# A change to a kernel

A Trainium2 kernel in Tile. Each change is traced through the code before it is run; then its result is given, and at the end why.

## The inputs

From the reference program:

~~~python
D_MODEL = 2048
BATCH = 1
SEQ = 512
DEPTH = 2
HEAD_DIM = 64
MIX_WIDTH = D_MODEL // 4
BRANCH_W = MIX_WIDTH // 2
N_HEADS = BRANCH_W // HEAD_DIM
N_IN_PARTS = 8
ROPE_THETA = 10000.0
DIL_PAIRS = ((128, 1), (512, 4), (2048, 16))
DIL_STEPS = 128
MOBA_BLOCK = 256
MOBA_TOPK = 3
DIFF_HEAD_DIM = HEAD_DIM // 2
Q_BLOCK = 128
RMS_EPS = 1e-6
N_ODD = DEPTH // 2
kernel_name = "hybrid_dilated_moba_diff_stickbreak"
_drawn_inputs = setup_inputs
def setup_inputs(seed: int = 0) -> dict:
    key = jax.random.key(seed)
    ks = jax.random.split(key, 8)
    x = jax.random.normal(ks[0], (BATCH, SEQ, D_MODEL), jnp.float32)
    norm_g = 1.0 + 0.02 * jax.random.normal(ks[1], (DEPTH, D_MODEL), jnp.float32)
    w_in = jax.random.normal(ks[2], (DEPTH, D_MODEL, N_IN_PARTS * BRANCH_W), jnp.float32) * D_MODEL ** -0.5
    w_out = jax.random.normal(ks[3], (DEPTH, MIX_WIDTH, D_MODEL), jnp.float32) * MIX_WIDTH ** -0.5
    diff_lam = 0.1 * jax.random.normal(ks[4], (N_ODD, 4, DIFF_HEAD_DIM), jnp.float32)
    diff_subln_g = 1.0 + 0.02 * jax.random.normal(ks[5], (N_ODD, HEAD_DIM), jnp.float32)
    final_norm_g = 1.0 + 0.02 * jax.random.normal(ks[6], (D_MODEL,), jnp.float32)
    return {"x": x, "norm_g": norm_g, "w_in": w_in, "w_out": w_out,
            "diff_lam": diff_lam, "diff_subln_g": diff_subln_g,
            "final_norm_g": final_norm_g}
def setup_inputs(seed=0):
    import zlib
    import numpy as np
    out = dict(_drawn_inputs(seed))
    spreads = {}
    factors = {'norm_g': 3.974, 'diff_lam': 5.062, 'diff_subln_g': 89.246, 'final_norm_g': 21.604}
    for name, (base, spread) in spreads.items():
        noise = np.random.default_rng([zlib.crc32(name.encode()), seed]).standard_normal(out[name].shape)
        drawn = base * np.exp(spread * noise) if base else spread * noise
        out[name] = __import__('jax').numpy.asarray(drawn.astype(out[name].dtype))
    for name, factor in factors.items():
        out[name] = (out[name] * factor).astype(out[name].dtype)
    return out
~~~

## The kernel

This version passes the check below.

~~~python
import math
from contextlib import ExitStack
import numpy as np
import ml_dtypes
import concourse.bass as bass
import concourse.tile as tile
import concourse.bacc as bacc
from concourse import mybir
from concourse.bass_utils import run_bass_kernel_spmd
F32 = mybir.dt.float32
F32R = mybir.dt.float32r
BF = mybir.dt.bfloat16
I32 = mybir.dt.int32
AF = mybir.ActivationFunctionType
OP = mybir.AluOpType
S = 512
D = 2048
KT = D // 128
NT = S // 128
HD = 64
EPS = 1e-6
NEG = -1e30
LAMBDA_INIT = 0.8 - 0.6 * math.exp(-0.3)
SWAP16 = [(i + 16) % 32 for i in range(32)]
OFF = [0, 512, 896, 1152]
WID = [512, 384, 256, 128]
QOFF = [0, 128, 384, 768]
UNITS = 40
KEEP = 2 * UNITS - 6
TW = 384
ORDER = [[(0, 0), (0, 1), (1, 0), (1, 1)], [(1, 0), (0, 0), (0, 1), (1, 1)]]
GATES = [[0, 1, 2, 3], [2, 0, 1, 3]]
POOL_SPLITS = set([4, 5, 7, 9, 10, 15, 17, 18, 19, 20, 21, 23, 24, 25, 26, 27, 30, 32, 33, 36, 42, 44, 46, 50, 52, 54, 56, 60, 62, 63, 65, 67, 70, 73, 74, 78, 79, 91, 93, 94, 95, 103, 104, 105, 107, 108, 114, 115, 116, 117, 118, 119, 120, 121, 122, 123, 127, 131, 133, 134, 136, 137, 140, 141, 142, 143, 147, 151, 157, 158, 160])
PRE = [2, 5]
LEAD = [0, 16]
WARM = 8
SCHED = [
    dict(
        c=[65, 129, 194, 266, 350, 419, 498, 516, 585, 646, 712, 768],
        k=[126, 133, 283, 313, 388, 435, 544, 582],
        h=[
            [174, 212, 231, 297],
            [227, 303, 324, 332],
            [330, 370, 386, 430],
            [399, 432, 511, 515],
            [468, 565, 583, 632],
            [517, 645, 662, 690],
            [604, 694, 710, 714],
            [645, 737, 757, 771],
        ],
        n=[[], []],
        y=[608, 719, 736, 996],
        g=[605, 671, 714, 769],
        e=[0, 2, 1, 0],
        s=[7, 33, 55],
    ),
    dict(
        c=[99, 133, 238, 257, 582, 642, 709, 797, 836, 933, 961, 1026],
        k=[114, 140, 245, 266, 598, 659, 792, 826],
        h=[
            [163, 194, 208, 525, 537, 543],
            [263, 336, 339, 546, 595, 598],
            [366, 391, 449, 605, 622, 660],
            [405, 424, 433, 666, 673, 676],
            [703, 713, 713, 767, 776, 805],
            [742, 769, 783, 810, 825, 830],
            [834, 857, 866, 894, 908, 972],
            [912, 942, 959, 978, 999, 1027],
        ],
        n=[[681, 694, 771], [841, 868, 902]],
        y=[995, 1011, 1016, 1568],
        g=[907, 991, 985, 1501],
        e=[3, 1, 0, 0],
        s=[45, 66, 82],
    ),
]
class Body:
    def __init__(self, ctx, tc, a):
        self.tc = tc
        self.nc = tc.nc
        self.a = a
        pool = lambda n, b, **k: ctx.enter_context(tc.tile_pool(name=n, bufs=b, **k))
        self.cp = pool("consts", 1)
        self.hp = pool("h", 1)
        self.wp = pool("w", 3)
        self.ap = pool("attn", 1)
        self.sp = pool("small", 4)
        self.ps = pool("ps", 1, space=bass.MemoryType.PSUM)
        self.dp = pool("spill", 1, space=bass.MemoryType.DRAM)
        self.raw = {}
        self.whi = {}
        self.wlo = {}
        self.nload = 0
        self.nsplit = 0
        self.gh = 0
    def bank(self, tag, name):
        n = {"acc": 2, "s": 3, "t": 2, "o": 1}[tag]
        return self.ps.tile([128, 512], F32, tag=tag, bufs=n, name=name)
    def consts(self):
        nc, a, cp = self.nc, self.a, self.cp
        def load(n, dt=F32, eng=None):
            t = cp.tile(list(a[n].shape), dt, name=n)
            (eng or nc.sync).dma_start(t, a[n])
            return t
        self.ident = load("ident")
        self.mask_a = load("mask_a", BF)
        self.cnt_a = load("cnt_a", BF)
        self.mask_c = load("mask_c", BF)
        self.negd = load("negd", BF)
        self.identb = load("identb", BF)
        self.blk = load("blk")
        self.ones = cp.tile([128, 1], F32, name="ones")
        nc.vector.memset(self.ones, 1.0)
        self.eps = cp.tile([128, 1], F32, name="eps")
        nc.vector.memset(self.eps, EPS)
        self.sg = load("sg")
        self.dlam = load("dlam")
    def const_work(self):
        nc, cp, dl = self.nc, self.cp, self.dlam
        pr = cp.tile([128, 2, 32], F32, name="lam_pr")
        sm = cp.tile([128, 2], F32, name="lam_sm")
        for i in range(2):
            nc.vector.scalar_tensor_tensor(pr[:, i], dl[:, 2 * i], 1.0, dl[:, 2 * i + 1],
                                           op0=OP.mult, op1=OP.mult, accum_out=sm[:, i:i + 1])
        ex = cp.tile([128, 2], F32, name="lam_ex")
        nc.scalar.activation(ex, sm, AF.Exp)
        self.neglam = cp.tile([128, 1], F32, name="neglam")
        nc.vector.tensor_tensor(self.neglam, ex[:, 1:2], ex[:, 0:1], op=OP.subtract)
        nc.vector.tensor_scalar(self.neglam, self.neglam, -LAMBDA_INIT, None, op0=OP.add)
        self.sgc = cp.tile([128, 1], F32, name="sgc")
        nc.vector.tensor_scalar(self.sgc, self.sg, 1.0 - LAMBDA_INIT, None, op0=OP.mult)
    def load_unit(self, part=0):
        u = self.nload
        if u >= 2 * UNITS:
            return
        if part == 2:
            self.nc.sync.dma_start(self.raw[0][:, 512:], self.a["w"][0][:, 512:])
            self.nload += 1
            return
        if part == 1:
            self.raw[0] = self.wp.tile([128, 1024], F32, tag="raw", bufs=3, name="raw")
            self.nc.sync.dma_start(self.raw[0][:, :512], self.a["w"][0][:, :512])
            return
        self.nload += 1
        t = self.wp.tile([128, 1024], F32, tag="raw", bufs=3, name="raw")
        self.nc.sync.dma_start(t, self.a["w"][u])
        self.raw[u] = t
    def split_half(self):
        u, half = divmod(self.nsplit, 2)
        if u >= 2 * UNITS:
            return
        self.nsplit += 1
        if u >= KEEP:
            if u == KEEP and half == 0:
                self.WH = self.hp.tile([128, 6, 1024], F32R, tag="HH", name="wkh")
                self.WL = self.hp.tile([128, 6, 1024], F32R, tag="HL", name="wkl")
            self.whi[u], self.wlo[u] = self.WH[:, u - KEEP], self.WL[:, u - KEEP]
        elif half == 0:
            self.whi[u] = self.wp.tile([128, 1024], F32R, tag="whi", bufs=2, name="whi")
            self.wlo[u] = self.wp.tile([128, 1024], F32R, tag="wlo", bufs=2, name="wlo")
        w = slice(512 * half, 512 * half + 512)
        t, h, l = self.raw[u][:, w], self.whi[u][:, w], self.wlo[u][:, w]
        self.nc.scalar.activation(h, t, AF.Copy)
        eng = self.nc.gpsimd if self.nsplit in POOL_SPLITS else self.nc.vector
        eng.tensor_tensor(l, t, h.bitcast(F32), op=OP.subtract)
    def tick(self, lead=2):
        while self.nload < min(self.gh // 2 + 4, 2 * UNITS):
            self.load_unit()
        while self.nsplit < min(self.gh + 1 + lead, 4 * UNITS):
            self.split_half()
        self.gh += 1
    def mm3(self, out, lh, ll, rh, rl, first, last):
        mm = self.nc.tensor.matmul
        mm(out, lhsT=lh, rhs=rh, start=first, stop=False)
        mm(out, lhsT=lh, rhs=rl, start=False, stop=False)
        mm(out, lhsT=ll, rhs=rh, start=False, stop=last)
    def rstd(self, ss, n, mul, add=None, eng=None):
        nc = self.nc
        eng = eng or nc.vector
        t = lambda nm, dt=F32: self.sp.tile([128, n], dt, name=nm, tag=f"{nm}{n}", bufs=2)
        v, b, y, nv, q = t("rs_v"), t("rs_b", I32), t("rs_y", I32), t("rs_n"), t("rs_q")
        if add is None:
            nc.vector.tensor_scalar(v, ss, mul, EPS, op0=OP.mult, op1=OP.add)
        else:
            nc.vector.scalar_tensor_tensor(v, ss, mul, add, op0=OP.mult, op1=OP.add)
        nc.vector.tensor_scalar(b, v.bitcast(I32), 1, None, op0=OP.logical_shift_right)
        nc.vector.tensor_scalar(y, b, -1.0, float(0x5F3759DF), op0=OP.mult, op1=OP.add)
        eng.tensor_scalar(nv, v, -0.5, None, op0=OP.mult)
        yf = y.bitcast(F32)
        r = self.sp.tile([128, n], F32, name="rs_r", tag=f"rs_r{n}", bufs=2)
        for i in range(3):
            eng.tensor_tensor(q, yf, yf, op=OP.mult)
            eng.tensor_tensor(q, q, nv, op=OP.mult)
            if eng is nc.vector:
                eng.scalar_tensor_tensor(r, q, 1.5, yf, op0=OP.add, op1=OP.mult)
            else:
                eng.tensor_scalar(q, q, 1.5, None, op0=OP.add)
                eng.tensor_tensor(r, q, yf, op=OP.mult)
            yf = r
        return r
    def rstd_exp(self, v, n):
        nc = self.nc
        t = lambda nm: self.sp.tile([128, n], F32, name=nm, tag=f"{nm}{n}", bufs=2)
        ln, y, nv, q, r = t("re_l"), t("re_y"), t("re_n"), t("re_q"), t("re_r")
        nc.scalar.activation(ln, v, AF.Ln)
        nc.vector.tensor_scalar(nv, v, -0.5, None, op0=OP.mult)
        nc.scalar.activation(y, ln, AF.Exp, scale=-0.5)
        nc.vector.tensor_tensor(q, y, y, op=OP.mult)
        nc.vector.tensor_tensor(q, q, nv, op=OP.mult)
        nc.vector.scalar_tensor_tensor(r, q, 1.5, y, op0=OP.add, op1=OP.mult)
        return r
    def new_h(self, l):
        self.HH = self.hp.tile([128, KT, S], F32R, tag="HH", name=f"hh{l}")
        self.HL = self.hp.tile([128, KT, S], F32R, tag="HL", name=f"hl{l}")
        if l:
            self.ss = self.ap.tile([128, S], F32, tag="ss", name=f"ss{l}")
    def make_h(self, x, l, kt, square=True, g=None):
        nc = self.nc
        if g is None:
            g = self.g[:, l, kt:kt + 1]
            nc.scalar.activation(self.HH[:, kt], x, AF.Copy, scale=g)
        else:
            nc.vector.tensor_scalar(self.HH[:, kt], x, g, None, op0=OP.mult)
        nc.vector.scalar_tensor_tensor(self.HL[:, kt], x, g, self.HH[:, kt].bitcast(F32),
                                       op0=OP.mult, op1=OP.subtract)
        if square:
            self.square(x, kt)
    def square(self, x, kt, w=S):
        nc = self.nc
        sq, ss = self.tmp("sq")[:, :w], self.ss[:, :w]
        nc.scalar.activation(sq, x, AF.Square)
        if kt == 0:
            nc.gpsimd.tensor_copy(ss, sq)
        else:
            nc.gpsimd.tensor_tensor(ss, ss, sq, op=OP.add)
    def load_x(self, src, kt, tag=None):
        if tag:
            x = self.ap.tile([128, 1280], F32, tag=tag, bufs=4, name="xr")[:, :S]
        else:
            x = self.tmp("xr")
        self.nc.sync.dma_start(x, src[kt])
        return x
    def stats(self, n=NT):
        p = self.bank("o", "ssp")
        for t in range(n):
            self.nc.tensor.matmul(p[:, t:t + 1], lhsT=self.ss[:, 128 * t:128 * t + 128], rhs=self.ones,
                                  start=True, stop=True)
        self.rcol = self.rstd(p[:, :n], n, 1.0 / D)
    def nat_squares(self, kt):
        nc = self.nc
        if kt == 0:
            self.ssn = self.sp.tile([128, NT, 2], F32, name="ssn0", tag="ssn0", bufs=1)
            self.xn = {}
        j = kt - 3
        if 0 <= j < 8:
            t = self.ap.tile([128, 1280], F32, tag="prob", bufs=4, name="xnat")[:, :1024]
            nc.sync.dma_start(t, self.a["xnat"][j // 2, :, 1024 * (j % 2):1024 * (j % 2) + 1024])
            self.xn[j] = t
        j = kt - 5
        if 0 <= j < 8:
            t = self.xn.pop(j)
            nc.scalar.activation(t, t, AF.Square, accum_out=self.ssn[:, j // 2, j % 2:j % 2 + 1])
    def nat_stats0(self):
        s = self.sp.tile([128, NT], F32, name="ssum0", tag="ssum0", bufs=1)
        self.nc.vector.tensor_tensor(s, self.ssn[:, :, 0], self.ssn[:, :, 1], op=OP.add)
        self.rcol = self.rstd(s, NT, 1.0 / D)
    def replicate(self, n=NT):
        p = self.bank("t", "rep")
        for t in range(n):
            self.nc.tensor.transpose(p[:, 128 * t:128 * t + 128],
                                     self.rcol[:, t:t + 1].to_broadcast([128, 128]), self.ident)
        self.Rp = p[:, :128 * n]
        self.R = self.ap.tile([128, S], F32, tag="R", bufs=1, name="R")
        self.nc.scalar.activation(self.R[:, :128 * n], p[:, :128 * n], AF.Copy)
    def tables(self, l):
        nc = self.nc
        t = self.ap.tile([128, 2, S], F32, tag="rope", name="rope")
        nc.sync.dma_start(t, self.a["rope"][l])
        self.cosr, self.sinr = t[:, 0], t[:, 1]
        nc.vector.tensor_tensor(self.cosr, self.cosr, self.R, op=OP.mult)
        nc.vector.tensor_tensor(self.sinr, self.sinr, self.R, op=OP.mult)
    def v_slot(self, u, half, kt, t):
        h, l = self.whi[u], self.wlo[u]
        w = slice(512 * half, 512 * half + 512)
        ts = slice(128 * t, 128 * t + 128)
        self.mm3(self.vps[t], self.HH[:, kt, ts], self.HL[:, kt, ts], h[:, w], l[:, w],
                 kt == 0, kt == KT - 1)
    def v_unit_half(self, u, half, kt):
        h, l = self.whi[u], self.wlo[u]
        w = slice(512 * half, 512 * half + 512)
        if u == 0 and half == 0:
            for x, y in ((self.HH, h), (self.HL, h), (self.HH, l)):
                for t in range(NT):
                    self.nc.tensor.matmul(self.vps[t], lhsT=x[:, kt, 128 * t:128 * t + 128], rhs=y[:, w],
                                          start=x is self.HH and y is h, stop=False)
            return
        for t in range(NT):
            ts = slice(128 * t, 128 * t + 128)
            self.mm3(self.vps[t], self.HH[:, kt, ts], self.HL[:, kt, ts], h[:, w], l[:, w],
                     kt == 0, kt == KT - 1)
    def v_evac(self, t):
        nc = self.nc
        if t == 0:
            self.V = self.ap.tile([128, NT, 8, 2, HD], F32R, tag="V", name="V")
        src = self.vps[t].rearrange("p (h d) -> p h d", d=HD)
        r = self.rcol[:, t:t + 1]
        nc.scalar.activation(self.V[:, t, :, 0], src, AF.Copy, scale=r)
        nc.vector.scalar_tensor_tensor(self.V[:, t, :, 1], src, r, self.V[:, t, :, 0].bitcast(F32),
                                       op0=OP.mult, op1=OP.subtract)
    def tmp(self, name):
        return self.ap.tile([128, S], F32, tag="tmp", bufs=7, name=name)
    def rope(self, acc, l):
        nc = self.nc
        c, s, h = self.tmp("rc"), self.tmp("rs"), self.tmp("rh")
        nc.vector.tensor_tensor(s, acc, self.sinr, op=OP.mult)
        nc.vector.tensor_tensor(c, acc, self.cosr, op=OP.mult)
        nc.vector.stream_shuffle(h, s, SWAP16)
        (nc.vector if l else nc.gpsimd).tensor_tensor(c, c, h, op=OP.add)
        return c
    def stack2(self, st, src, two):
        nc = self.nc
        for i in range(2):
            p = slice(64 * i, 64 * i + 64)
            o = slice(64 - 64 * i, 128 - 64 * i)
            if two:
                a, b = 2 * i, 2 * i + 1
                nc.scalar.activation(st[p, a], src[p], AF.Copy)
                nc.vector.tensor_tensor(st[p, b], src[p], st[p, a].bitcast(F32), op=OP.subtract)
                nc.gpsimd.dma_start(st[o, a], st[p, b])
                nc.gpsimd.dma_start(st[o, b], st[p, a])
            else:
                a = 4 + i
                nc.scalar.activation(st[p, a], src[p], AF.Copy)
                nc.vector.tensor_tensor(st[o, a], src[p], st[p, a].bitcast(F32), op=OP.subtract)
    def stack4(self, st, src, key):
        nc = self.nc
        z = 4 * key
        hi, lo = self.tmp("hi"), self.tmp("lo")
        sf = st.bitcast(F32)
        nc.scalar.activation(hi.bitcast(F32R), src, AF.Copy)
        nc.vector.tensor_tensor(lo.bitcast(F32R), src, hi, op=OP.subtract)
        for i in range(4):
            p = slice(32 * i, 32 * i + 32)
            nc.sync.dma_start(sf[0:32, z + i], hi[p])
            nc.gpsimd.dma_start(sf[32:64, z + i], lo[p])
        if key:
            nc.gpsimd.dma_start(sf[64:96, z:z + 4], sf[32:64, z:z + 4])
            nc.gpsimd.dma_start(sf[96:128, z:z + 4], sf[0:32, z:z + 4])
        else:
            nc.gpsimd.dma_start(sf[64:128, z:z + 4], sf[0:64, z:z + 4])
    def softmax(self, prob, m, den, sm, qk, mask, scale, counts):
        nc = self.nc
        b01, b2, b3 = (self.bank("s", f"s{i}") for i in range(3))
        place = {0: b01[:, 0:128], 1: b01[:, 128:384], 2: b2[:, :384], 3: b3}
        for t in (3, 2, 0, 1):
            qk(place[t], t)
        for t in (3, 2, 0, 1):
            n = 128 * (t + 1)
            p = prob[:, QOFF[t]:QOFF[t] + n]
            nc.vector.tensor_tensor_reduce(p, place[t], mask[:, 512 - n:], -scale, 3e38,
                                           OP.add, OP.min, m[:, t:t + 1])
            kw = {} if counts else dict(accum_out=den[:, t:t + 1])
            nc.scalar.activation(p, p, AF.Exp, bias=m[:, t:t + 1], scale=-1.0, **kw)
        if counts:
            for t in (3, 2, 0, 1):
                n = 128 * (t + 1)
                p = prob[:, QOFF[t]:QOFF[t] + n]
                nc.vector.scalar_tensor_tensor(p, p, 1.0, self.cnt_a[:, 512 - n:], op0=OP.mult, op1=OP.mult,
                                               accum_out=den[:, t:t + 1])
    def cols(self, name):
        t = self.sp.tile([128, 4], F32, name=name, tag=name)
        return t
    def ab_head(self, br, h, Q, mask, counts):
        nc = self.nc
        st = {}
        i = h % 2
        def qk(out, t):
            n = 128 * (t + 1)
            for arr in range(2):
                nc.tensor.matmul(out, lhsT=Q()[:, 2 * i + arr, 128 * t:128 * t + 128], rhs=Q()[:, 4 + i, :n],
                                 start=arr == 0, stop=arr == 1)
        def s1():
            prob = st["p"] = self.ap.tile([128, 1280], F32, tag="prob", bufs=4, name="prob")
            m, den = self.cols("m"), self.cols("den")
            self.softmax(prob, m, den, None, qk, mask, 0.125, counts)
            nc.vector.reciprocal(den, den)
            for t in (3, 2, 1, 0):
                p = prob[:, QOFF[t]:QOFF[t] + 128 * (t + 1)]
                nc.vector.tensor_scalar(p, p, den[:, t:t + 1], None, op0=OP.mult)
        steps = [s1] + self.tail_steps(st, 4 * br + h)
        return steps
    def scratch(self, lead, i, name):
        if not lead:
            return self.ap.tile([128, 1280], F32, tag="prob", bufs=4, name=name)
        if i == 0:
            self.scr = self.ap.tile([128, 2, 1280], F32, tag="pt", bufs=1, name="scr")
        return self.scr[:, i]
    def c_head(self, h, Q, lead=False):
        nc = self.nc
        st = {}
        def sub(j):
            i = (2 * h + j) % 4
            def qk(out, t):
                n = 128 * (t + 1)
                nc.tensor.matmul(out, lhsT=Q()[:, i, 128 * t:128 * t + 128], rhs=Q()[:, 4 + i, :n],
                                 start=True, stop=True)
            if j:
                prob = st["p1"] = self.scratch(lead, h % 2, "prob1")
            else:
                prob = st["p"] = self.ap.tile([128, 1280], F32, tag="prob", bufs=4, name="prob")
            if j == 0:
                if h % 2 == 0:
                    self.den[h // 2] = self.sp.tile([128, 4, 2], F32, name="den2", tag="den2")
                st["d0"] = den = self.den[h // 2][:, :, h % 2]
            else:
                st["d1"] = den = self.cols("den")
            self.softmax(prob, self.cols("m"), den, None, qk, self.mask_c, 1.0 / math.sqrt(32.0), False)
        def comb():
            p0, p1, d0, d1 = st["p"], st["p1"], st["d0"], st["d1"]
            nc.vector.reciprocal(d1, d1)
            nc.vector.scalar_tensor_tensor(d1, d1, self.neglam[:, 0:1], d0, op0=OP.mult, op1=OP.mult)
            for t in (3, 2, 1, 0):
                s = slice(QOFF[t], QOFF[t] + 128 * (t + 1))
                nc.vector.scalar_tensor_tensor(p0[:, s], p1[:, s], d1[:, t:t + 1], p0[:, s],
                                               op0=OP.mult, op1=OP.add)
        return [lambda: sub(0), lambda: sub(1), comb] + self.tail_steps(st, h)
    def new_pt(self, st):
        t = self.ap.tile([128, 2, 1280], F32R, tag="pt", bufs=1, name="pt")
        st["h"], st["l"] = t[:, 0], t[:, 1]
    def tail_steps(self, st, vh):
        nc = self.nc
        def tr(c, bank, col):
            for t in range(c, NT):
                nc.tensor.transpose(bank[:, col + 128 * (t - c):col + 128 * (t - c) + 128],
                                    st["p"][:, QOFF[t] + 128 * c:QOFF[t] + 128 * c + 128], self.ident)
        def evac(src, o, w):
            h, l = st["h"][:, o:o + w], st["l"][:, o:o + w]
            nc.scalar.activation(h, src, AF.Copy)
            nc.vector.tensor_tensor(l, src, h.bitcast(F32), op=OP.subtract)
        def t1():
            self.new_pt(st)
            for c in range(2):
                b = self.bank("t", "pt")
                tr(c, b, 0)
                evac(b[:, :WID[c]], OFF[c], WID[c])
        def t2():
            b = self.bank("t", "pt")
            tr(2, b, 0)
            tr(3, b, 256)
            evac(b[:, :384], OFF[2], 384)
        return [t1, t2, lambda: self.pv(st, vh)]
    def pv(self, st, vh):
        nc = self.nc
        b = self.bank("o", "ops")
        for c in range(NT):
            for k in "hl":
                nc.tensor.matmul(b[:, 128 * c:], lhsT=self.V[:, c, vh], rhs=st[k][:, OFF[c]:OFF[c] + WID[c]],
                                 start=c == 0 and k == "h", stop=c == NT - 1 and k == "l")
        i = vh % 2
        if i == 0:
            self.O[vh // 2] = self.ap.tile([128, S], F32, tag="opair", bufs=4, name="opair")
        o = self.O[vh // 2]
        p = slice(64 * i, 64 * i + 64)
        q = slice(64 - 64 * i, 128 - 64 * i)
        t = self.tmp("ot")
        nc.scalar.activation(t[p], b[q], AF.Copy)
        nc.vector.tensor_tensor(o[p], b[p], t[p], op=OP.add)
    def d_head(self, h, Q, lead=False):
        nc = self.nc
        st = {}
        i = h % 2
        def d1():
            b01, b2, b3 = (self.bank("s", f"z{k}") for k in range(3))
            z = st["z"] = {0: b01[:, 0:128], 1: b01[:, 128:384], 2: b2[:, :384], 3: b3}
            e = st["e"] = self.ap.tile([128, 1280], F32, tag="prob", bufs=4, name="spe")
            for t in (3, 2, 0, 1):
                for arr in range(2):
                    nc.tensor.matmul(z[t], lhsT=Q()[:, 2 * i + arr, 128 * t:128 * t + 128],
                                     rhs=Q()[:, 4 + i, :128 * (t + 1)], start=arr == 0, stop=False)
                nc.tensor.matmul(z[t][:, 128 * t:], lhsT=self.identb, rhs=self.negd, start=False, stop=True)
            groups = [(b3, slice(768, 1280)), (b2[:, :384], slice(384, 768)), (b01[:, :384], slice(0, 384))]
            st["g"] = groups
            re = st["r"] = self.scratch(lead, i, "spr")
            for zz, w in groups:
                nc.scalar.activation(e[:, w], zz, AF.Abs)
            for zz, w in groups:
                nc.scalar.activation(re[:, w], zz, AF.Relu)
            for zz, w in groups:
                nc.scalar.activation(e[:, w], e[:, w], AF.Exp, scale=-1.0)
            for zz, w in groups:
                nc.scalar.activation(e[:, w], e[:, w], AF.Ln, bias=1.0)
        def d3(ts):
            e, z, re = st["e"], st["z"], st["r"]
            st["p"] = e
            for t in ts:
                n = 128 * (t + 1)
                ew = e[:, QOFF[t]:QOFF[t] + n]
                nc.vector.tensor_tensor_scan(ew[:, ::-1], re[:, QOFF[t]:QOFF[t] + n][:, ::-1], ew[:, ::-1], 0.0,
                                             op0=OP.add, op1=OP.add)
                nc.vector.tensor_tensor(ew, z[t], ew, op=OP.subtract)
                nc.scalar.activation(ew, ew, AF.Exp)
        return [d1, lambda: d3((3, 2)), lambda: d3((1, 0))] + self.tail_steps(st, 4 + h)
    def gate(self, acc, pr):
        nc = self.nc
        g = self.tmp("gr")
        nc.vector.scalar_tensor_tensor(g, acc, 0.5, self.R, op0=OP.mult, op1=OP.mult)
        self.G[pr] = g
    def silu(self, pr):
        nc = self.nc
        g, t = self.G[pr], self.tmp("gt")
        nc.scalar.activation(t, g, AF.Tanh)
        nc.vector.scalar_tensor_tensor(g, t, 1.0, g, op0=OP.add, op1=OP.mult)
    def y_pair(self, pr, e):
        nc = self.nc
        y = self.tmp("y")
        (nc.gpsimd if e & 2 else nc.vector).tensor_tensor(y, self.O[pr], self.G[pr], op=OP.mult)
        nc.scalar.activation(self.YH[:, pr], y, AF.Copy)
        (nc.gpsimd if e & 1 else nc.vector).tensor_tensor(self.YL[:, pr], y, self.YH[:, pr].bitcast(F32),
                                                          op=OP.subtract)
    def subln(self, pr):
        nc = self.nc
        st = {}
        def sq():
            st["sq"] = self.tmp("osq")
            nc.scalar.activation(st["sq"], self.O[pr], AF.Square)
        def ms():
            p = self.bank("os"[pr], "msp")
            for t in range(NT):
                nc.tensor.matmul(p[:, 2 * t:2 * t + 2], lhsT=st["sq"][:, 128 * t:128 * t + 128], rhs=self.blk,
                                 start=True, stop=True)
            den = self.den[pr].rearrange("p a b -> p (a b)")
            d2 = self.sp.tile([128, 8], F32, name="d2", tag="d2", bufs=2)
            nc.vector.scalar_tensor_tensor(d2, den, EPS, den, op0=OP.mult, op1=OP.mult)
            v = self.sp.tile([128, 8], F32, name="msv", tag="msv", bufs=2)
            nc.vector.scalar_tensor_tensor(v, p[:, :2 * NT], 1.0 / HD, d2, op0=OP.mult, op1=OP.add)
            r = self.rstd_exp(v, 2 * NT)
            st["rb"] = self.tmp("rb").rearrange("p (a b) -> p a b", b=HD)
            nc.vector.tensor_copy(st["rb"], r.unsqueeze(2).to_broadcast([128, 8, HD]))
        def rep():
            p = self.bank("os"[pr], "msr")
            for t in range(NT):
                nc.tensor.transpose(p[:, 128 * t:128 * t + 128],
                                    st["rb"][:, 2 * t:2 * t + 2].rearrange("p a b -> p (a b)"), self.ident)
            o = self.O[pr]
            nc.vector.scalar_tensor_tensor(o, p, self.sgc[:, 0:1], o, op0=OP.mult, op1=OP.mult)
        return [sq, ms, rep]
    def open_proj(self, l, xsrc, tw):
        self.pl, self.pw, self.px = l, tw, xsrc
        self.xs, self.accs = {}, {}
    def get_x(self, k):
        if k < KT:
            self.xs[k] = self.load_x(self.px, k, "prob" if self.pl else None)
    def open_dc(self, dc):
        self.tick()
        if dc == 0:
            for k in range(3):
                self.get_x(k)
        self.accs[dc] = self.bank("acc" if dc < 2 or dc >= PRE[self.pl] else "s", "oacc")[:, :self.pw]
    def part(self, dc, j):
        u, k = self.pl * UNITS + 32 + dc // 2, dc % 2
        h = self.whi[u].rearrange("p (k e d) -> p k e d", k=2, e=4)[:, k]
        lo = self.wlo[u].rearrange("p (k e d) -> p k e d", k=2, e=4)[:, k]
        e = GATES[self.pl][j]
        self.mm3(self.accs[dc], h[:, e], lo[:, e], self.YH[:, e, :self.pw], self.YL[:, e, :self.pw],
                 j == 0, j == 3)
    def outproj(self, evac):
        for dc in range(KT):
            self.get_x(dc + 3)
            if dc < PRE[self.pl]:
                self.part(dc, 3)
            else:
                self.open_dc(dc)
                for j in range(4):
                    self.part(dc, j)
            evac(dc, self.accs.pop(dc), self.xs.pop(dc))
    def last(self):
        nc = self.nc
        xa = self.ap.tile([128, 10, TW], F32, tag="V", name="x2a")
        xb = self.ap.tile([128, 6, TW], F32, tag="pt", bufs=1, name="x2b")
        X = [xa[:, i] if i < 10 else xb[:, i - 10] for i in range(KT)]
        nat = self.ap.tile([128, 2, D], F32, tag="st", bufs=2, name="nat")
        xn, gr = nat[:, 0], nat[:, 1]
        self.ss = self.ap.tile([128, S], F32, tag="ss", name="ssf")
        ssn = self.sp.tile([128, 5], F32, name="ssn", tag="ssn", bufs=1)
        tb = {}
        def after(dc):
            if dc < KT - 1:
                self.square(X[dc], dc, TW)
            else:
                sq = self.tmp("sq")
                nc.scalar.activation(sq[:, :TW], X[dc], AF.Square)
            nc.scalar.activation(X[dc], X[dc], AF.Copy, scale=self.g[:, 2, dc:dc + 1])
            return sq if dc == KT - 1 else None
        def evac(dc, acc, xr):
            nc.vector.tensor_tensor(X[dc], acc, xr[:, :TW], op=OP.add)
            if dc:
                after(dc - 1)
            if dc == 8:
                nc.sync.dma_start(gr, self.a["grow"])
            if dc == 6:
                nc.scalar.preload_act_table_set("natural_log_exp_and_others")
            if dc % 4 == 0:
                tb[0] = self.bank("t", "xnp")
            c = 128 * (dc % 4)
            if dc < KT - 2:
                nc.tensor.transpose(tb[0][:, c:c + 128], xr[:, TW:], self.ident)
            else:
                tb[dc] = xr
            if dc % 4 == 3:
                n = 512 if dc < KT - 1 else 256
                nc.scalar.activation(xn[:, 128 * dc - 384:128 * dc - 384 + n], tb[0][:, :n], AF.Copy)
        self.outproj(evac)
        sq15 = after(KT - 1)
        def fast_rstd(ss, n, bl, bn):
            t = lambda nm: self.sp.tile([128, n], F32, name=nm, tag=f"{nm}{n}", bufs=1)
            ln, y, nv, q, r = t("fr_l"), t("fr_y"), t("fr_n"), t("fr_q"), t("fr_r")
            nc.scalar.activation(ln, ss, AF.Ln, bias=bl, scale=1.0 / D)
            nc.vector.tensor_scalar(nv, ss, -0.5 / D, bn, op0=OP.mult, op1=OP.add)
            nc.scalar.activation(y, ln, AF.Exp, scale=-0.5)
            if n == 1:
                nc.vector.scalar_tensor_tensor(q, y, nv[:, 0:1], y, op0=OP.mult, op1=OP.mult)
            else:
                nc.vector.tensor_tensor(q, y, y, op=OP.mult)
                nc.vector.tensor_tensor(q, q, nv, op=OP.mult)
            nc.vector.scalar_tensor_tensor(r, q, 1.5, y, op0=OP.add, op1=OP.mult)
            return r
        def scale_t(dcs, eng, out=True):
            r = self.Rp if eng is nc.vector else self.R[:, :TW]
            for dc in dcs:
                eng.tensor_tensor(X[dc], X[dc], r, op=OP.mult)
                if out:
                    put_t([dc])
        def put_t(dcs):
            for dc in dcs:
                nc.sync.dma_start(self.a["out_t"][dc], X[dc])
        def nat_evac(j, b, o, n):
            w = slice(o, o + n)
            nc.vector.tensor_tensor(xn[:, w], b[:, :n], xn[:, w], op=OP.add)
            sq = self.tmp("sqn")[:, :n]
            nc.scalar.activation(sq, xn[:, w], AF.Square, accum_out=ssn[:, j:j + 1])
        def nat_gain(j):
            w = slice(512 * j, 512 * j + 512)
            nc.gpsimd.tensor_tensor(xn[:, w], xn[:, w], gr[:, w], op=OP.mult)
        def nat_mm(out, us, es=range(4)):
            h, lo = self.whi[KEEP - 2 + us[0]], self.wlo[KEEP - 2 + us[0]]
            if len(us) == 2:
                i = us[0] - 2
                f = lambda w: w[:, i:i + 2].rearrange("p u (k e d) -> p e (u k) d", k=2, e=4)
                h, lo = f(self.WH), f(self.WL)
            else:
                f = lambda w: w.rearrange("p (k e d) -> p e k d", k=2, e=4)
                h, lo = f(h), f(lo)
            o = out.rearrange("p (k d) -> p k d", d=128)
            for e in es:
                self.mm3(o, self.YH[:, e, TW:], self.YL[:, e, TW:], h[:, e], lo[:, e], e == 0, e == 3)
        def nat_stats():
            p = self.bank("o", "ssp")
            for t in range(3):
                for sq in (self.ss, sq15):
                    nc.tensor.matmul(p[:, t:t + 1], lhsT=sq[:, 128 * t:128 * t + 128], rhs=self.ones,
                                     start=sq is self.ss, stop=sq is sq15)
            self.rcol = fast_rstd(p[:, :3], 3, self.eps[:, 0:1], -0.5 * EPS)
        bl = self.sp.tile([128, 5], F32, name="bl", tag="bl", bufs=1)
        def nat_sum(j):
            add = bl[:, j - 1:j] if j else self.eps[:, 0:1]
            nc.scalar.activation(bl[:, j:j + 1], ssn[:, j:j + 1], AF.Identity, bias=add, scale=1.0 / D)
            if j == 3:
                nc.scalar.activation(bl[:, 4:5], bl[:, 3:4], AF.Copy, scale=-0.5)
        nb = self.bank("s", "nacc")
        nat_mm(nb[:, :256], [0], (0, 1, 2))
        nat_stats()
        nat_mm(nb[:, :256], [0], (3,))
        nat_mm(nb[:, 256:], [1])
        self.replicate(3)
        nat_evac(0, nb, 0, 512)
        nat_sum(0)
        scale_t([11, 12], nc.gpsimd, False)
        scale_t([0, 1, 2], nc.vector)
        put_t([11])
        nat_gain(0)
        nb = self.bank("s", "nacc")
        nat_mm(nb, [2, 3])
        scale_t([3], nc.vector)
        nat_evac(1, nb, 512, 512)
        nat_sum(1)
        scale_t([13], nc.gpsimd, False)
        put_t([12])
        scale_t([4, 5, 6], nc.vector)
        nat_gain(1)
        nb = self.bank("s", "nacc")
        nat_mm(nb, [4, 5])
        put_t([13])
        scale_t([7], nc.vector)
        nat_evac(2, nb, 1024, 512)
        nat_sum(2)
        scale_t([8, 9], nc.vector)
        nb = self.bank("acc", "nacc")
        nat_mm(nb[:, :256], [6])
        scale_t([10, 14], nc.vector)
        nat_evac(3, nb, 1536, 256)
        nat_sum(3)
        nat_mm(tb[0][:, 256:], [7], (0,))
        for k in range(2):
            nc.tensor.matmul(tb[0][:, 256 + 128 * k:384 + 128 * k], lhsT=tb[KT - 2 + k][:, TW:], rhs=self.ident,
                             start=False, stop=False)
        nat_mm(tb[0][:, 256:], [7], (1, 2, 3))
        scale_t([15], nc.vector)
        sq = self.tmp("sqn")[:, :256]
        nc.scalar.activation(sq, tb[0][:, 256:], AF.Square, accum_out=ssn[:, 4:5])
        r = fast_rstd(ssn[:, 4:5], 1, bl[:, 3:4], bl[:, 4:5])
        for o, src, end in ((1024, xn, 1280), (1280, xn, 1536), (1536, xn, 0), (1792, tb[0], 2048)):
            w = slice(o, o + 256)
            s = src[:, w] if src is xn else src[:, 256:]
            nc.vector.scalar_tensor_tensor(xn[:, w], s, r[:, 0:1], gr[:, w], op0=OP.mult, op1=OP.mult)
            if end:
                w = slice(min(o, 1536), end)
                nc.sync.dma_start(self.a["out_n"][:, w], xn[:, w])
        for o in (0, 512):
            w = slice(o, o + 512)
            nc.scalar.activation(xn[:, w], xn[:, w], AF.Copy, scale=r[:, 0:1])
            nc.scalar.dma_start(self.a["out_n"][:, w], xn[:, w])
    def layer(self, l, xsrc, tw):
        u0 = l * UNITS
        order, gates, sched = ORDER[l], GATES[l], SCHED[l]
        lead = LEAD[l]
        seq = [("c", i) for i in range(lead)] + [("v", i) for i in range(KT)] + [("c", i) for i in range(lead, 48)]
        first = 0
        if l == 0:
            first = KT
            self.vps = [self.bank("s", "v") for _ in range(3)] + [self.bank("t", "v")]
            for kt in range(KT):
                if kt == 0:
                    self.make_h(self.x0.pop(0), 0, 0, False, self.xg[:, S:S + 1])
                    self.split_half()
                    self.split_half()
                    self.make_h(self.x0.pop(1), 0, 1, False)
                self.tick()
                if kt + 2 < KT:
                    self.make_h(self.x0.pop(kt + 2), 0, kt + 2, False)
                if kt + 5 < KT:
                    self.x0[kt + 5] = self.load_x(self.a["xt"], kt + 5)
                self.nat_squares(kt)
                if kt == 2:
                    self.consts()
                if kt == 10:
                    self.const_work()
                self.v_unit_half(u0 + kt // 2, kt % 2, kt)
        seq = seq[first:]
        self.O, self.G, self.den = {}, {}, {}
        st, rot = {}, {}
        todo = []
        at = lambda pos, f: todo.append((pos, len(todo), f))
        def head(br, h):
            Q = lambda: st[br, h // 2]
            if l == 0:
                return self.ab_head(br, h, Q, self.mask_c if br else self.mask_a, br == 0)
            return (self.d_head if br else self.c_head)(h, Q, 8 * order.index((br, h // 2)) < LEAD[1])
        def done_chunk(ci, acc):
            if ci >= 8:
                self.gate(acc, gates[ci - 8])
                return
            (br, pr), isk = order[ci // 2], ci % 2
            if not isk:
                st[br, pr] = self.ap.tile([128, 8, S], F32R, tag="st", bufs=2, name="st")
            if l == 1 and br == 1:
                rot[ci] = t = self.tmp("dq")
                self.nc.vector.scalar_tensor_tensor(t, acc, 1.0 if isk else 0.125, self.R,
                                                    op0=OP.mult, op1=OP.mult)
            else:
                rot[ci] = self.rope(acc, l)
        def stack(ci):
            (br, pr), isk = order[ci // 2], ci % 2
            if l == 1 and br == 0:
                self.stack4(st[br, pr], rot.pop(ci), isk)
            else:
                self.stack2(st[br, pr], rot.pop(ci), not isk)
        def ynew():
            y = self.ap.tile([128, 8, S], F32R, tag="st", bufs=2, name="y")
            self.YH, self.YL = y[:, 0:4], y[:, 4:8]
        accs = {}
        at(sched["s"][0], self.stats if l else self.nat_stats0)
        at(sched["s"][1], self.replicate)
        at(sched["s"][2], lambda: self.tables(l))
        if l == 0:
            for t in range(NT):
                at(16, lambda t=t: self.v_evac(t))
        else:
            at(88, lambda: self.nc.scalar.preload_act_table_set("natural_log_exp_and_others"))
            for t in range(NT):
                at(16 * (lead + KT) - 12 + 4 * t, lambda t=t: self.v_evac(t))
        at(16 * (len(seq) - 12) - 1, ynew)
        for ci in range(12):
            at(sched["c"][ci], lambda ci=ci: done_chunk(ci, accs.pop(ci)))
            if ci < 8:
                at(sched["k"][ci], lambda ci=ci: stack(ci))
        for i in range(8):
            br, pr = order[i // 2]
            for pos, f in zip(sched["h"][i], head(br, 2 * pr + i % 2), strict=True):
                at(pos, f)
            if l == 1 and br == 0 and i % 2 == 1:
                for pos, f in zip(sched["n"][pr], self.subln(pr), strict=True):
                    at(pos, f)
        for i, pr in enumerate(gates):
            at(sched["g"][i], lambda pr=pr: self.silu(pr))
            at(sched["y"][i], lambda pr=pr, e=sched["e"][i]: self.y_pair(pr, e))
        todo.sort()
        self.open_proj(l, xsrc, tw)
        n = len(seq)
        for slot in range(4 * (n + PRE[l])):
            i, q = divmod(slot, 4)
            if q == 0:
                if i < n:
                    self.tick()
                    kind, hu = seq[i]
                    if kind == "c" and hu % 4 == 0:
                        accs[hu // 4] = self.bank("acc", "acc")
                    if kind == "v" and hu == 0:
                        self.vps = [self.bank("acc", "v"), self.bank("acc", "v"),
                                    self.bank("t", "v"), self.bank("o", "v")]
                else:
                    self.open_dc(i - n)
            while todo and todo[0][0] < 4 * slot + 4:
                todo.pop(0)[2]()
            if i >= n:
                if q < 3:
                    self.part(i - n, q)
                continue
            u, half = divmod(u0 * 2 + first + i, 2)
            if kind == "v":
                self.v_slot(u, half, hu, (0, 2, 3, 1)[q] if hu == 0 else q)
            else:
                h, lo = self.whi[u], self.wlo[u]
                j = 4 * half + q
                kt = 8 * (hu // 2 % 2) + j
                w = slice(128 * j, 128 * j + 128)
                self.mm3(accs[hu // 4], h[:, w], lo[:, w], self.HH[:, kt], self.HL[:, kt], kt == 0, kt == KT - 1)
        for _, _, f in todo:
            f()
    def run(self):
        nc = self.nc
        self.x0 = {}
        zero = self.cp.tile([128, S], BF, name="zero")
        nc.vector.memset(zero, 0.0)
        warm = self.bank("o", "warm")
        for i in range(WARM):
            nc.tensor.matmul(warm, lhsT=zero[:, :128], rhs=zero, start=True, stop=True)
        self.g = self.cp.tile([128, 3, KT], F32, name="gcols")
        self.xg = self.ap.tile([128, 1280], F32, tag="prob", bufs=4, name="xg")[:, :S + 3 * KT]
        nc.sync.dma_start(self.xg, self.a["xg"])
        self.x0[0] = self.xg[:, :S]
        nc.scalar.preload_act_table_set("exp_and_others")
        self.load_unit(1)
        self.load_unit(2)
        self.x0[1] = self.load_x(self.a["xt"], 1)
        nc.gpsimd.tensor_copy(self.g.rearrange("p a b -> p (a b)"), self.xg[:, S:])
        self.load_unit()
        for kt in range(2, 5):
            self.x0[kt] = self.load_x(self.a["xt"], kt)
        self.new_h(0)
        self.layer(0, self.a["xt"], S)
        x1d = self.dp.tile([KT, 128, S], F32, name="x1d")
        self.new_h(1)
        def evac0(dc, acc, xr):
            x1 = self.tmp("x1")
            nc.vector.tensor_tensor(x1, acc, xr, op=OP.add)
            nc.sync.dma_start(x1d[dc], x1)
            xl[dc] = x1
            if dc:
                self.make_h(xl.pop(dc - 1), 1, dc - 1)
        xl = {}
        self.outproj(evac0)
        self.make_h(xl.pop(KT - 1), 1, KT - 1)
        self.layer(1, x1d, TW)
        self.last()
def _tables(half, rep):
    inv = (np.float32(10000.0) ** (-np.arange(half, dtype=np.float32) / np.float32(half))).astype(np.float32)
    ang = (np.arange(S, dtype=np.float32)[:, None] * inv[None, :]).astype(np.float32)
    cos, sin = np.cos(ang).astype(np.float32), np.sin(ang).astype(np.float32)
    c, s = [], []
    for p in range(128):
        q = (p // 32) % (half // 16)
        f = 16 * q + p % 16
        c.append(cos[:, f])
        s.append(sin[:, f] if p % 32 < 16 else -sin[:, f])
    return np.ascontiguousarray(np.stack(c)), np.ascontiguousarray(np.stack(s))
def _consts():
    cosab, sinab = _tables(32, 0)
    cosc, sinc = _tables(16, 0)
    q = np.arange(128)[:, None]
    j = np.arange(512)[None, :] - 384
    dist = q - j
    cnt = ((dist <= 128).astype(np.float32) + (dist % 4 == 0) + (dist % 16 == 0)) * (dist >= 0)
    mask_a = np.where(cnt > 0, 0.0, NEG).astype(ml_dtypes.bfloat16)
    mask_c = np.where(dist >= 0, 0.0, NEG).astype(ml_dtypes.bfloat16)
    s = np.arange(128)[:, None]
    t = np.arange(128)[None, :]
    negd = np.where(t < s, 0.0, NEG).astype(ml_dtypes.bfloat16)
    blk = np.zeros((128, 2), np.float32)
    blk[:64, 0] = 1
    blk[64:, 1] = 1
    return dict(ident=np.eye(128, dtype=np.float32), identb=np.eye(128).astype(ml_dtypes.bfloat16),
                rope=np.stack([np.stack([cosab, sinab], 1), np.stack([cosc, sinc], 1)]),
                cnt_a=cnt.astype(ml_dtypes.bfloat16),
                mask_a=mask_a, mask_c=mask_c, negd=negd, blk=blk)
def _weights(w_in, w_out):
    perm = np.concatenate([np.arange(0, 16), np.arange(32, 48), np.arange(16, 32), np.arange(48, 64)])
    pairs = [np.concatenate([64 * h + perm for h in (2 * p, 2 * p + 1)]) for p in range(2)]
    plain = [np.arange(128 * p, 128 * p + 128) for p in range(2)]
    out = np.empty((2, UNITS, 128, 1024), w_in.dtype)
    for l in range(2):
        w = w_in[l]
        lead = LEAD[l] // 2
        v = np.concatenate([w[:, 512:768], w[:, 1536:1792]], axis=1)
        out[l, lead:lead + 8] = v.reshape(8, 2, 128, 512).transpose(0, 2, 1, 3).reshape(8, 128, 1024)
        cols = []
        for br, p in ORDER[l]:
            sel = pairs[p] if l == 0 else plain[p]
            cols += [1024 * br + sel, 1024 * br + 256 + sel]
        for e in GATES[l]:
            cols.append(1024 * (e // 2) + 768 + plain[e % 2])
        for i, c in enumerate(cols):
            at = 2 * i + 8 * (2 * i >= lead)
            out[l, at:at + 2] = w[:, c].reshape(2, 8, 128, 128).transpose(0, 2, 1, 3).reshape(2, 128, 1024)
        out[l, 32:40] = w_out[l].reshape(4, 128, 8, 2, 128).transpose(2, 1, 3, 0, 4).reshape(8, 128, 1024)
    return out.reshape(2 * UNITS, 128, 1024)
_PROG = {}
def _build(ins):
    nc = bacc.Bacc("TRN2", target_bir_lowering=False, num_devices=1)
    a = {n: nc.dram_tensor(n, v.shape, mybir.dt.from_np(v.dtype), kind="ExternalInput").ap()
         for n, v in ins.items()}
    a["out_t"] = nc.dram_tensor("out_t_dram", (KT, 128, TW), F32, kind="ExternalOutput").ap()
    a["out_n"] = nc.dram_tensor("out_n_dram", (128, D), F32, kind="ExternalOutput").ap()
    with tile.TileContext(nc) as tc, ExitStack() as ctx:
        body = Body(ctx, tc, a)
        ctx.enter_context(tc.manual_schedule())
        body.run()
    return nc
def kernel(x, norm_g, w_in, w_out, diff_lam, diff_subln_g, final_norm_g):
    x, norm_g, w_in, w_out = (np.asarray(v) for v in (x, norm_g, w_in, w_out))
    diff_lam, diff_subln_g, final_norm_g = (np.asarray(v) for v in (diff_lam, diff_subln_g, final_norm_g))
    ins = _consts()
    ins["xt"] = np.ascontiguousarray(x[0].T).reshape(KT, 128, S)
    ins["w"] = _weights(w_in, w_out)
    g = np.stack([norm_g[0], norm_g[1], final_norm_g])
    ins["xg"] = np.concatenate([ins["xt"][0], g.reshape(3, KT, 128).transpose(2, 0, 1).reshape(128, 3 * KT)], axis=1)
    ins["xnat"] = np.ascontiguousarray(x[0]).reshape(NT, 128, D)
    ins["dlam"] = np.ascontiguousarray(np.broadcast_to(diff_lam[0][None], (128, 4, 32)))
    ins["sg"] = np.concatenate([diff_subln_g[0], diff_subln_g[0]]).reshape(128, 1)
    ins["grow"] = np.ascontiguousarray(np.broadcast_to(final_norm_g[None], (128, D)))
    nc = _build(ins)
    r = run_bass_kernel_spmd(nc, [ins], core_ids=[0])
    out_t, out_n = r.results[0]["out_t_dram"], r.results[0]["out_n_dram"]
    return np.concatenate([out_t.reshape(D, TW).T, out_n], axis=0).reshape(1, S, D)
~~~

## The check

Each version is built for the chip and then run in the instruction-level simulator with its race detector on. The run must end, and the outputs must be finite and agree with the reference within bounds. A version can fail by a data race, a semaphore race, a deadlock, NaN or inf, wrong values, a read of memory that it has not written, or a refusal by the build. The simulator fills memory that was never written with NaN and refuses most reads of bytes that still belong to an earlier tile. Tile gives a tile its slot at its first write; tiles of one tag take their slots in the order in which the code first writes them, while other ready work may be reordered; a deadlock over slots is found when the kernel is built.

## Change 1, to the kernel above

~~~diff
--- before.py
+++ after.py
@@ -31,7 +31,7 @@
 ORDER = [[(0, 0), (0, 1), (1, 0), (1, 1)], [(1, 0), (0, 0), (0, 1), (1, 1)]]
 GATES = [[0, 1, 2, 3], [2, 0, 1, 3]]
 POOL_SPLITS = set([4, 5, 7, 9, 10, 15, 17, 18, 19, 20, 21, 23, 24, 25, 26, 27, 30, 32, 33, 36, 42, 44, 46, 50, 52, 54, 56, 60, 62, 63, 65, 67, 70, 73, 74, 78, 79, 91, 93, 94, 95, 103, 104, 105, 107, 108, 114, 115, 116, 117, 118, 119, 120, 121, 122, 123, 127, 131, 133, 134, 136, 137, 140, 141, 142, 143, 147, 151, 157, 158, 160])
-PRE = [2, 5]
+PRE = [5, 5]
 LEAD = [0, 16]
 WARM = 8
 SCHED = [
~~~

### Trace

1. The single hunk turns `PRE = [2, 5]` into `PRE = [5, 5]`, so only layer 0 moves. `PRE[0]` is read in three places: the trip count `4 * (n + PRE[l])`, the tag choice in `open_dc` ("acc" or "s"), and the split in `outproj` between `part(dc, 3)` and a full `open_dc`. Touched: PSUM tags "acc" and "s", when `tick()` runs, and through it tags "raw", "whi" and "wlo".

2. Loop range. For l=0, `seq = seq[first:]` leaves n = 48. The loop ran 200 slots and now runs 212, with positions below 848. Slots 192, 196, 200, 204 and 208 call `open_dc(0..4)`; each is followed by `part(dc, q)` for q = 0, 1, 2. The fourth part of each stays in `outproj`, under `if dc < PRE[self.pl]: self.part(dc, 3)`.

3. Are YH entries ready for the added parts? `GATES[0]` gives e = 0, 1, 2 for j = 0, 1, 2. Their `y_pair` calls sit at 608, 719 and 736, before position 768. The e = 3 call is at 996, beyond 848, so it is issued by `for _, _, f in todo: f()` ahead of `outproj`. No operand is missing here.

4. PSUM banks. dc 0 and 1 take the two "acc" banks, last held by chunks 10 and 11, whose gates are at 712 and 768. dc 2, 3 and 4 now take the three "s" banks, last used by head 7's `s1` at 645. dc 5 takes "acc" after `evac(0)`. Each accumulator starts at j = 0 in its own bank, so no other group's start clears it. Banks suffice.

5. Weight tiles. `split_half` creates `whi` and `wlo` with `bufs=2`, one tile per unit, for units below KEEP = 74. `part` uses `u = self.pl * UNITS + 32 + dc // 2`: unit 32 for dc 0 and 1, unit 33 for dc 2 and 3, unit 34 for dc 4. Layer 0 therefore needs three units by dc 4. Is unit 32 finished by then?

6. Tick counts by hand. Sixteen ticks come from the v loop and 48 from `seq`, so gh = 64 at `open_dc(0)`. `while self.nsplit < min(self.gh + 1 + lead, 4 * UNITS)` with lead 2 gives:
   - dc 0: nsplit reaches 67, so the last half is 66, unit 33 half 0.
   - dc 1: nsplit 68, half 67, unit 33 half 1.
   - dc 2: nsplit 69, half 68, unit 34 half 0, a new `whi` and `wlo`.
   - dc 3: half 69, unit 34 half 1.
   - dc 4: half 70, unit 35 half 0, another new pair.

   Slots alternate, so unit 34 takes unit 32's slot and unit 35 takes unit 33's.

7. When is unit 32 last read? By `part(0, 3)` and `part(1, 3)` in `outproj`, both issued after `open_dc(2)`, `open_dc(3)` and `open_dc(4)`. With PRE[0] = 2, `open_dc(2)` came inside `outproj` after both of those parts, so unit 32 was finished when unit 34 was split. That order is now reversed.

8. Following the wait. The first write of unit 34 is `self.nc.scalar.activation(h, t, AF.Copy)` in `split_half`. It needs unit 32's slot, which is released only after all its accessors, `part(0, 3)` and `part(1, 3)` included. Those need YH[3], written by `nc.scalar.activation(self.YH[:, pr], y, AF.Copy)` at 996, later on ScalarE. The Trainium skill's PSUM page says the ScalarE queue is strict FIFO, so that copy sits behind the blocked split. The circle: unit 34 split, slot release, `part(0, 3)`, YH[3] copy, unit 34 split.

9. A second circle runs through TensorE: `part(4, 0)` reads unit 34 and precedes `part(0, 3)` in issue order; the skill's TensorE page says matmuls start in program order. Could reordering open either circle? The body runs under `tc.manual_schedule()`, whose name indicates that the written order is kept; its implementation is not printed. In the written order both circles are closed.

10. Does layer 1 suffer likewise with its 5? Units 72 and 73 take the two slots, and units 74 onward go to `self.WH` and `self.WL`, six entries held to the end. Layer 1's early opening has room for three units; layer 0's does not. The "raw" loads advance by the same tick rule, and each raw tile's readers are its already issued splits, so they add nothing.

11. Weighing: operands and banks hold, but the two-slot weight tags cannot keep units 32, 33 and 34 together. The forecast is a deadlock over slots of "whi" and "wlo", met at `open_dc(2)` of layer 0 and most likely found while the kernel is built. A stale-tile read would be the alternative only if the slot were handed over early, which release after all accessors excludes.

Verdict before the run: it deadlocks (chance of passing: 3 in 100).

### Result

The version deadlocked.

~~~text
DeadlockException: Deadlock detected!
Tile whi_1978 (needed by I-1980, InstActivation from kernel.py::163) is waiting for a slot of tag 'whi' (without tag= or offset=, a tile's tag is its name) of pool 'w' (bufs=2); all of that tag's slots are held by whi_1871, whi_1927.
Tile raw_2004 (needed by I-2005, InstDMACopy from kernel.py::146) is waiting for a slot of tag 'raw' (without tag= or offset=, a tile's tag is its name) of pool 'w' (bufs=3); all of that tag's slots are held by raw_1869, raw_1925, raw_1976.
If the tiles on a line above must be live at the same time, raise bufs= for their tag or give some of them another tag.
  line 950, in kernel: nc = _build(ins)
  line 933, in _build: with tile.TileContext(nc) as tc, ExitStack() as ctx:
~~~

## Trying a fix

Steps 6 to 8 found this fault. whi_1978 is likely unit 34, refused while whi_1871 and whi_1927, likely units 32 and 33, hold both slots; raw_2004 follows. Units 34 and 35 need other space: tag "V" fits both pairs, idle after position 771 until layer 1's v_evac.

~~~diff
--- before.py
+++ after.py
@@ -156,4 +156,9 @@
                 self.WL = self.hp.tile([128, 6, 1024], F32R, tag="HL", name="wkl")
             self.whi[u], self.wlo[u] = self.WH[:, u - KEEP], self.WL[:, u - KEEP]
+        elif u in (34, 35):
+            if u == 34 and half == 0:
+                self.WX = self.ap.tile([128, 4, 1024], F32R, tag="V", name="wx")
+            i = 2 * (u - 34)
+            self.whi[u], self.wlo[u] = self.WX[:, i], self.WX[:, i + 1]
         elif half == 0:
             self.whi[u] = self.wp.tile([128, 1024], F32R, tag="whi", bufs=2, name="whi")
~~~

Unit 34 is first split at slot 200, position 800, after the last pv at 771, so V is free. Units 36 and 37 return to "whi" and "wlo" at open_dc(6) and open_dc(8), after units 32 and 33 are finished. The new tile has V's 4096 elements per partition, so no space is added. The main risk is a hidden ordering fault around the "s" banks or YH[3]; the printed positions show none. Chance of passing: 91 in 100.

The patched version passed the check.

The run confirms that units 34 and 35 in tag "V" free "whi" and "wlo" for five early groups; it was not run on a chip. The patch cures the fault and keeps `PRE = [5, 5]`. It adds two waits: unit 34's split now waits for layer 0's last `pv`, and layer 1's first V write waits for the readers of units 34 and 35. By the same count `bufs=4` on both weight tags should do too, if SBUF has room; that was not run. Three would not be enough, because `open_dc(4)` splits unit 35 while unit 32 still waits for `part(0, 3)`.

## Why change 1 failed

The rule comes from the code and the message: a tag's slot is free only when its tile's last reader is done, so a split that finds all `bufs` slots held deadlocks when the last reader it waits for, or work that this reader needs, stands behind that split on an engine that keeps its order. A split that merely waits for readers issued before it is harmless.

With `PRE = [2, 5]`, layer 0 opened dc 2 in `outproj` after `part(0, 3)` and `part(1, 3)`, so unit 32's last reads were issued before unit 34's first split, and two slots were enough.

On a chip. The build stops while the instructions are being ordered, so no program exists and nothing reaches a chip.

The trace in hindsight. Steps 5 to 8 decided it: the third unit at dc 2, then the ScalarE order behind YH entry 3. Their recounted values stand: nsplit 67 to 71, halves 66 to 70.

Step 10's "so they add nothing" holds for the cause: tag "raw" adds a wait to the message, but no circle of its own. Unit 34's raw tile is read by halves 68 and 69, the blocked splits, so at dc 4 the load of unit 37 finds three raw slots held. The message lists that wait, which follows from the first one: the patched version passed with tag "raw" unchanged.

Step 9 rested on the name of `manual_schedule`, whose body is not printed. The result settles that no escaping order was found, and that the build refuses rather than handing a slot over early.

To carry over. When a change opens more output groups before their last part is issued, count the weight units those groups keep live, and any unit split ahead of its group, against the tag's `bufs`. Where they exceed it, check whether the last part, or work that it waits on, is written after the split that needs the slot.
